# A change to a kernel

A Trainium2 kernel in raw Bass. Each change is traced through the code before it is run; then its result is given, and at the end why.

## The inputs

From the reference program:

~~~python
D_MODEL = 1024
BATCH = 1
SEQ = 256
DEPTH = 2
EPS = 1e-6
D_FF = 2816
CONV_WIDTH = 4
D_RG = D_MODEL // 2
RG_BLOCKS = 8
RG_C = 8.0
ML_HEADS = 4
D_ML = D_MODEL // 2
ML_HEAD_DIM = D_ML // ML_HEADS
ML_CHUNK = 128
D_AB_IN = 2 * D_RG + 4 * D_ML + 2 * ML_HEADS
NSA_HEADS = 16
NSA_GROUPS = 4
NSA_HEAD_DIM = 64
NSA_KV = NSA_GROUPS * NSA_HEAD_DIM
NSA_WIDTH = NSA_HEADS * NSA_HEAD_DIM
CMP_BLOCK = 32
CMP_STRIDE = 16
CMP_HIDDEN = 256
SEL_BLOCK = 64
SEL_TOPN = 8
WINDOW = 256
NSA_QBLOCK = 64
NSA_BRANCHES = 3
D_NSA_IN = NSA_WIDTH + 6 * NSA_KV + NSA_BRANCHES * NSA_HEADS
FORCED_SCORE = 1e6
N_EVEN = (DEPTH + 1) // 2
N_ODD = DEPTH // 2
PLE_DIM = 256
Q_BLOCK = 128
MLA_HEADS = 8
MLA_Q_LORA = 384
MLA_KV_LORA = 256
MLA_NOPE = 64
MLA_ROPE = 32
MLA_V = 64
MLA_QK = MLA_NOPE + MLA_ROPE
ROPE_THETA = 10000.0
GDN_HEADS = 4
GDN_DK = 128
GDN_DV = 128
GDN_CONV = 4
GDN_CHUNK = 64
GDN_KW = GDN_HEADS * GDN_DK
GDN_VW = GDN_HEADS * GDN_DV
GDN_CONV_CH = 2 * GDN_KW + GDN_VW
def setup_inputs(seed=0):
    out = dict(first_inputs(seed))
    for name, value in second_inputs(seed + 1).items():
        if name != "x":
            out[name + "_2"] = value
    return out
def setup_inputs(seed=0):
    import zlib
    import numpy as np
    out = dict(_drawn_inputs(seed))
    spreads = {}
    factors = {'rg_b_r': 8.0,
     'rg_b_i': 8.0,
     'ml_conv_b': 3.748,
     'ml_b_i': 200.0,
     'nsa_pe_k': 5.193,
     'nsa_k_b1': 8.0,
     'nsa_v_b1': 5.232,
     'nsa_b_gate': 2.873,
     'ln_ffn1_2': 3.174,
     'mla_q_a_norm_2': 8.0,
     'mla_kv_a_norm_2': 6.59,
     'mla_q_norm_2': 8.0,
     'mla_k_norm_2': 8.0,
     'gdn_out_norm_2': 10.957,
     'dsa_q_norm_2': 99.048,
     'dsa_k_norm_2': 31.201,
     'dsa_kidx_norm_2': 49.915,
     'ln_ffn2_2': 3.887,
     'ln_ple_2': 161.804}
    for name, (base, spread) in spreads.items():
        noise = np.random.default_rng([zlib.crc32(name.encode()), seed]).standard_normal(out[name].shape)
        drawn = base * np.exp(spread * noise) if base else spread * noise
        out[name] = jnp.asarray(drawn.astype(out[name].dtype))
    for name, factor in factors.items():
        out[name] = (out[name] * factor).astype(out[name].dtype)
    return out
~~~

## The kernel

This version passes the check below. Parts that the changes do not touch are left out, as marked.

~~~python
import numpy as np
import concourse.bass as bass
from concourse import mybir
from collections import namedtuple
from contextlib import ExitStack
F32 = mybir.dt.float32
I32 = mybir.dt.int32
R32 = mybir.dt.float32r
ALU = mybir.AluOpType
ACT = mybir.ActivationFunctionType
AX = mybir.AxisListType
MUL, ADD, SUB, MAX, MIN = ALU.mult, ALU.add, ALU.subtract, ALU.max, ALU.min
# ... lines 13 to 16 left out
NW = 20000
# ... lines 18 to 29 left out
    both = lambda r: plain(f"nsa_kw1.{r}", 1024) + plain(f"nsa_vw1.{r}", 1024)
# ... lines 31 to 52 left out
    at, out = 0, {}
# ... lines 54 to 59 left out
        self.at, self.sem, self.names = {}, {}, []
# ... lines 61 to 68 left out
    def wait_ge(self, *names):
        for name in names if self.e is not None else ():
            sem, val = self.b.at[name]
            if self.met.get(sem, 0) < val:
                self.met[sem] = val
                self.e.wait_ge(self.b.sem[sem], val)
# ... lines 75 to 79 left out
    def done(self, inst, inc, sem=None, by=1):
# ... lines 81 to 90 left out
    def tt(self, out, a, b, op, inc=None, back=1):
        self.hold(back)
        self.done(self.e and self.e.tensor_tensor(out, a, b, op), inc)
    def ts(self, out, a, s1, s2, op0, op1, inc=None, back=1):
        self.hold(back)
        if s2 is None:
            self.done(self.e and self.e.tensor_scalar(out, a, s1, None, op0), inc)
        else:
            self.done(self.e and self.e.tensor_scalar(out, a, s1, s2, op0, op1), inc)
    def stt(self, out, a, s, b, op0, op1, inc=None, back=1):
        self.hold(back)
        self.done(self.e and self.e.scalar_tensor_tensor(out, a, s, b, op0, op1), inc)
    def cp(self, out, a, inc=None, back=1):
        self.hold(back)
        self.done(self.e and self.e.tensor_copy(out, a), inc)
    def rec(self, out, a, inc=None, back=1):
        self.hold(back)
        self.done(self.e and self.e.reciprocal(out, a), inc)
    def red(self, out, a, op, inc=None, back=1, negate=False):
        self.hold(back)
        self.done(self.e and self.e.tensor_reduce(out, a, AX.X, op, negate=negate), inc)
    def scan(self, out, a, b, init, op0, op1, inc=None, back=1):
        self.hold(back)
        self.done(self.e and self.e.tensor_tensor_scan(out, a, b, init, op0, op1), inc)
    def sumsq(self, junk, a, acc, inc=None, back=1):
# ... lines 116 to 118 left out
    def least(self, out, a, b, scale, acc, inc=None, back=1):
# ... lines 120 to 122 left out
    def set(self, out, v, inc=None, back=1):
        self.hold(back)
        self.done(self.e and self.e.memset(out, v), inc)
    def max8(self, out, a, inc=None, back=1):
        self.hold(back)
        self.done(self.e and self.e.max(out, a), inc)
    def strike(self, out, m, a, v, inc=None, back=1):
# ... lines 130 to 133 left out
    def rsqrt1(self, y, x, t, inc=None):
        self.tt(t, y, y, MUL)
        self.stt(t, t, 0.5, x, MUL, MUL)
        self.stt(y, t, 1.5, y, SUB, MUL, inc=inc)
    def rsqrt2(self, y, x, t, inc=None):
# ... lines 139 to 141 left out
        self.stt(y, t, 5.0, y, ADD, MUL, inc=inc)
    def rsqrt(self, y, x, t, inc=None):
# ... lines 144 to 146 left out
    def dma(self, dst, src, sem, inc=None):
        self.done(self.e and self.e.dma_start(dst, src), inc, sem, 16)
class Scal(Lane):
    def act(self, out, a, f, inc=None, back=1, **kw):
        self.hold(back)
        self.done(self.e and self.e.activation(out, a, f, **kw), inc)
    def dma(self, dst, src, sem, inc=None):
        self.done(self.e and self.e.dma_start(dst, src), inc, sem, 16)
class Mats(Lane):
    def mm(self, out, l, r, start, stop, inc=None):
        inst = self.e and self.e.matmul(out, l, r, start=start, stop=stop)
        if inc is not None:
            self.done(inst, inc)
    def tr(self, out, a, ident, inc=None):
        inst = self.e and self.e.transpose(out, a, ident)
        if inc is not None:
            self.done(inst, inc)
    def mm3(self, out, lh, ll, rh, rl, start, stop, inc=None):
# ... lines 165 to 172 left out
        self.q, self.ends, self.before = list(range(len(self.aps))), [()] * len(self.aps), {}
    def take(self, use):
        k = self.q.pop(0)
        assert self.where.setdefault(use, k) == k, use
        self.before[use] = self.ends[k]
        return use
    def free(self, use):
        return self.before[use]
    def give(self, use, *ends):
        k = self.where[use]
        self.q.append(k)
        self.ends[k] = ends
# ... lines 185 to 187 left out
def build(nc, wts, vecs, rows4, rowb, cons, rgw, xin, out):
    ctx = ExitStack()
    with ctx:
# ... lines 191 to 204 left out
        ps = Banks([ctx.enter_context(nc.psum_tensor(f"ps{i}", [128, 512], F32))[:, :] for i in range(8)])
        book = Book()
        def v3(ap, a):
            return ap.rearrange("p (a b) -> p a b", a=a)
        def fl(ap):
            return ap.rearrange("p a b -> p (a b)")
        def over(ap, n, m):
            return ap.unsqueeze(1).to_broadcast([ap.shape[0], n, m])
# ... lines 213 to 217 left out
        XF = v3(work[:, 0:2048], 8)
# ... lines 219 to 221 left out
        hs = lambda h: slice(h * 128, h * 128 + 128)
        IDN, ONES, CAUS = con("ident"), con("ones"), con("caus")
# ... lines 224 to 229 left out
        def sm(n):
            a = fill["small"]
            fill["small"] = a + n
            assert a + n <= 1024, a + n
            return small[:, a:a + n]
# ... lines 235 to 240 left out
        NG, W2 = work[:, 18432:18816], work[:, 18816:19072]
# ... lines 242 to 249 left out
        def ahead(name, n=2):
            q = POS[name] + n
            return WHOLE[q] if q < len(WHOLE) else None
# ... lines 253 to 290 left out
        def hi(A, name, which=None):
# ... lines 292 to 299 left out
        def lo(E, name, which=None):
            for part in (parts(name) if which is None else which) if name else ():
                if part in parts(name) and f"{name}:lo{part}" not in E.mine and on_pool(name, part) == E.pool:
                    wh, wl, w = cut(name, part)
                    E.wait_ge(f"{name}:hi{part}")
                    E.tt(wl, w, wh.bitcast(F32), SUB, inc=f"{name}:lo{part}")
# ... lines 306 to 309 left out
        def cm_pe(P, piece, t, head=None, between=None):
# ... lines 311 to 326 left out
        def tms_pe(P, pieces, nk, n, t, between=None, head=None):
# ... lines 328 to 349 left out
        def tm_pe(P, use, w3, nk, n, src, *needs):
            for i in range(2):
                ps.take(f"{use}{i}")
                P.wait_ge(*needs, *ps.free(f"{use}{i}"))
                for kt in range(nk):
                    P.mm(ps[f"{use}{i}"][:, 0:n], src[:, kt, i * 128:i * 128 + 128], w3[:, kt, :], kt == 0, kt == nk - 1,
                         inc=f"{use}{i}" if kt == nk - 1 else None)
                ps.give(f"{use}{i}", f"{use}{i}.e")
# ... lines 358 to 360 left out
        def in_dve(V, t, q, src, back=1):
# ... lines 362 to 403 left out
        DG, RB = work[:, NW - 512:NW - 256], work[:, NW - 256:NW]
# ... lines 405 to 475 left out
            def act(A):
                norm.act(A)
                for n in range(2):
                    for i in range(2):
                        A.wait_ge(f"{t}.gx{i}{n}")
                        A.act(SQ4[:, n, i, :], quarter(n, i), ACT.Square, accum_out=n_s5[:, 2 * n + i:2 * n + i + 1],
                              inc=f"{t}.sq2" if n and i else None)
# ... lines 483 to 509 left out
        def row_pe(P, t, use=None):
# ... lines 511 to 515 left out
        def row_dve(V, t, use=None):
            V.wait_ge(f"{t}.rb")
            V.cp(RB, ps[use or f"{t}.rb"][:, 0:256], inc=f"{t}.rbe")
        def softplus_dve(V, t, step, dst, x, t1, t2, t3, inc=None):
# ... lines 520 to 924 left out
        def ab_mixer(prev):
# ... lines 926 to 940 left out
            TOT, HT = v3(at(16928, 1032), 8), at(17960, 1024)
# ... lines 942 to 1002 left out
            def gates_pe(P):
                P.wait_ge("ab.bd00", "ab.bd01", "ab.bd10", "ab.bd11")
                for c in range(4):
                    use = f"ab.rg{c}"
                    ps.take(use)
                    P.wait_ge(f"ab_x.{c // 2}.cv", *ps.free(use))
# ... lines 1009 to 1011 left out
            def kt_pe(P):
                ps.take("ab.kt")
                P.wait_ge("ab_k.0.si", "ab_k.1.si", *ps.free("ab.kt"))
# ... lines 1015 to 1017 left out
            def kq_pe(P, c):
                use = f"ab.kq{c}"
                ps.take(use)
                P.wait_ge("ab_q.0.si", "ab_q.1.si", *ps.free(use))
# ... lines 1022 to 1024 left out
            def two_heads_pe(P, use, end, f, *needs):
                for pr in range(2):
                    ps.take(f"{use}{pr}")
                    P.wait_ge(*needs, *ps.free(f"{use}{pr}"))
# ... lines 1029 to 1116 left out
            def taps_act(A, piece):
                XP, D, w, b, m, o = place[piece[:-2]]
                q = int(piece[-1])
                A.wait_ge(f"{piece}.e")
                for u in range(2):
                    c = 2 * q + u
                    A.act(D[:, c, :], XP[:, c, 4:260], ACT.Identity, scale=w[:, 3 * m + o + c:3 * m + o + c + 1], bias=b[:, o + c:o + c + 1],
                          inc=f"{piece}.di" if u else None, back=1 + u)
            def silu_of(A, piece):
                D = place[piece[:-2]][1]
                d = D[:, 2 * int(piece[-1]):2 * int(piece[-1]) + 2, :]
                A.wait_ge(f"{piece}.cv")
                A.act(d, d, ACT.Silu, inc=f"{piece}.si")
# ... lines 1130 to 1154 left out
            def act(A):
# ... lines 1156 to 1158 left out
                A.wait_ge("ab_if:ld")
# ... lines 1160 to 1215 left out
                for c in range(2):
                    for pr in range(2):
                        A.wait_ge(f"ab.tv{c}{pr}")
# ... lines 1219 to 1239 left out
            def rows_dve(V, piece, dst):
                V.wait_ge(piece)
                V.tt(dst, v3(ps[piece], 2), over(RB, 2, 256), MUL, inc=f"{piece}.e")
# ... lines 1243 to 1245 left out
            def taps_dve(V, piece):
                XP, D, w, _, m, o = place[piece[:-2]]
                q = int(piece[-1])
                V.wait_ge(f"{piece}.di")
                for k in range(3):
                    for u in range(2):
                        c = 2 * q + u
                        V.stt(D[:, c, :], XP[:, c, 1 + k:257 + k], w[:, k * m + o + c:k * m + o + c + 1], D[:, c, :], MUL, ADD,
                              inc=f"{piece}.cv" if k == 2 and u else None, back=2 if k or u else 1)
# ... lines 1255 to 1259 left out
            def dve(V):
# ... lines 1261 to 1291 left out
                V.wait_ge("ab_q.0.di")
# ... lines 1293 to 1303 left out
                V.wait_ge("ab_q.1.di")
# ... lines 1305 to 1390 left out
        def nsa_mixer(prev):
# ... lines 1392 to 1394 left out
            CK = [v3(buf(1024), 4), v3(buf(1024), 4)]
            CG = v3(buf(2048), 32)
            QT = v3(buf(2048), 8)
            HID, T1, HT = buf(240), buf(240), buf(256)
            HR = buf(480).rearrange("p (m a q) -> p m a q", m=2, a=2)
            KC = buf(60).rearrange("p (a e c) -> p a e c", a=2, e=2)
# ... lines 1401 to 1405 left out
            KS = [CK[n][:, 0:2, :] for n in range(2)]
# ... lines 1407 to 1425 left out
            def scores_pe(P, n):
# ... lines 1427 to 1429 left out
                P.wait_ge("nsa_k0.0.e", "nsa_k1.0.e", *ps.free(f"nsa.s{n}0"), *ps.free(f"nsa.s{n}1"))
# ... lines 1431 to 1474 left out
            def heads_pe(P):
# ... lines 1476 to 1509 left out
            def heads_act(A):
# ... lines 1511 to 1596 left out
            def compress_pe(P, r):
# ... lines 1598 to 1601 left out
                P.wait_ge(f"nsa_vw1.{r}:ld")
# ... lines 1603 to 1610 left out
            def block_keys_pe(P):
                ps.take("nsa.kc")
                P.wait_ge("nsa_w2:ld", "nsa.hid", *ps.free("nsa.kc"))
                for e in range(2):
                    for m in range(2):
# ... lines 1616 to 1630 stand in the diff
                for a in range(2):
# ... lines 1632 to 1635 left out
            def hidden_pe(P):
                ps.take("nsa.ht")
                P.wait_ge("nsa.hh.e", *ps.free("nsa.ht"))
                for m in range(2):
                    P.tr(ps["nsa.ht"][:, hs(m)], HT[:, hs(m)], IDN, inc="nsa.ht" if m else None)
                ps.give("nsa.ht", "nsa.ht.e")
            def pe(P):
                cm_pe(P, "nsa_c0", t, norm)
# ... lines 1644 to 1659 stand in the diff
            def act(A):
                norm.act(A)
                for piece in ("nsa_c0", "nsa_c1", "nsa_q0.0", "nsa_q0.1"):
                    hi(A, ahead(piece))
# ... lines 1664 to 1673 stand in the diff
                for i in range(2):
# ... lines 1675 to 1681 left out
            def scaled(V, piece, dst):
                V.wait_ge(piece)
                V.tt(dst, v3(ps[piece], 2), over(RB, 2, 256), MUL, inc=f"{piece}.e")
# ... lines 1685 to 1702 left out
            def gelu_dve(V):
                V.wait_ge("nsa.ht")
                for n in range(2):
                    V.tt(v3(HID[:, n * 120:n * 120 + 120], 2), v3(ps["nsa.ht"][:, 0:256], 2)[:, :, n * 64:n * 64 + 60],
                         each(vec("nsa_v_b1") if n else vec("nsa_k_b1"), 2, 60), ADD, inc="nsa.ht.e" if n else None, back=1 + n)
                V.tt(T1, HID, HID, MUL)
                V.ts(T1, T1, 0.044715, 1.0, MUL, ADD)
                V.tt(T1, T1, HID, MUL, inc="nsa.g1")
# ... lines 1711 to 1716 left out
            def dve(V):
# ... lines 1718 to 1724 left out
                spread_dve(V, 0)
# ... lines 1726 to 1736 stand in the diff
                for i in range(2):
                    V.wait_ge(f"nsa_gt{i}")
                    V.stt(GT[:, i, :], ps[f"nsa_gt{i}"][:, 0:48], n_r[:, i:i + 1], row("nsa_b_gate"), MUL, ADD, inc=f"nsa_gt{i}.e")
                for i in range(2):
# ... lines 1741 to 1758 stand in the diff
                          inc=f"nsa.cs{i}.e")
# ... lines 1760 to 1764 left out
                    V.tt(sx.rearrange("p (a r e) -> p a r e", a=2, r=4), sx.rearrange("p (a r e) -> p a r e", a=2, r=4),
# ... lines 1766 to 1772 stand in the diff
                    V.tt(v3(VC[0:120, a * 512:a * 512 + 512], 8), over(ps["nsa.vc"][0:120, a * 64:a * 64 + 64], 8, 64),
# ... lines 1774 to 1784 left out
        def even_mixer(prev):
# ... lines 1786 to 1797 left out
            QT, KT = v3(at(2048, 2048), 8), v3(at(4096, 2048), 8)
            Q3, K3, V3 = v3(at(7168, 1024), 4), v3(at(14336, 1024), 4), v3(at(15360, 1024), 4)
            KBG, VB, KD, XX, T = [two_(a) for a in (8192, 9216, 10240, 13312, 15360)]
            ATm, QKM, XB4, U, TB4, AM = [[at(a + 512 * i, 256) if a != 11264 else at(a + 256 * i, 256) for i in range(2)]
                                         for a in (11264, 12288, 13312, 12544, 13568, 16384)]
# ... lines 1803 to 1809 stand in the diff
            R = [at(1536, 256)[0:4, :], at(1792, 256)[0:4, :], at(16640, 256)[0:4, :]]
            CQ, CT, CK = v3(at(2048, 768), 2), v3(at(2816, 1280), 5), v3(at(5632, 512), 2)
# ... lines 1812 to 1818 left out
            GA, G, BE, g1, g2, g3 = [sm(8) for _ in range(6)]
            CE, EE = sm(16), sm(16)
            BR, KBC, KDC = [sm(8) for _ in range(3)]
# ... lines 1822 to 1824 left out
            RN = y20[:, 4:20]
            RK = RN[:, 8:16]
            st, sq, x8, y8, t8 = sm(24), sm(8), sm(8), sm(8), sm(8)
            cw = lambda n: (lambda kk, c: vec("gdn_conv_w_2")[:, kk * 12 + n * 4 + c:kk * 12 + n * 4 + c + 1])
            bdT = con("bdT")
            wq, wkv = v3(raw("ev_qup"), 3), v3(raw("ev_kvup"), 2)
            place = {"ev_gk": (K3, 1), "ev_gq": (Q3, 0), "ev_gv": (V3, 2)}
# ... lines 1832 to 1838 stand in the diff
                                 fin=(OY[:, h // 2, :], f"ev.ot{h // 2}") if h % 2 else None))
            def kv_pe(P):
# ... lines 1841 to 1843 left out
                for kts in (range(2), range(2, 4), range(4, 8)):
                    for i in range(2):
                        P.wait_ge(*ps.free(f"ev.kv{i}"))
# ... lines 1847 to 1867 left out
            def sums_pe(P, n):
                D = KSQ if n else QSQ
                if n:
                    ps.take("ev.dr")
                    P.wait_ge(*ps.free("ev.dr"))
                P.wait_ge(f"ev.sq{n}", "par.hot")
                for h in range(4):
                    k = 4 * n + h
                    P.mm(ps["ev.dr"][0:8, 0:256], hot[:, 7 - k:15 - k], D[:, h * 256:h * 256 + 256], k == 4, k == 3,
                         inc="ev.dr" if k == 3 else None)
                if not n:
                    ps.give("ev.dr", "ev.drc")
            def sums_turn_pe(P):
                ps.take("ev.dn")
                P.wait_ge("ev.drc", *ps.free("ev.dn"))
                for i in range(2):
                    P.tr(ps["ev.dn"][:, i * 8:i * 8 + 8], SR[:, hs(i)], IDN[0:8, 0:8], inc="ev.dn" if i else None)
                ps.give("ev.dn", "ev.dne")
# ... lines 1886 to 1894 left out
            def four_pe(P, use, end, f, *needs):
                ps.take(use)
# ... lines 1897 to 1903 stand in the diff
# ... lines 1904 to 1912 left out
            def decay_pe(P):
                for i in range(2):
# ... lines 1915 to 1922 stand in the diff
                blocks_pe(P, f"ev.qk{i}", f"ev.qkm{i}", lambda h, e, r, c: (tok(K3, h, e), tok(Q3, h, e)), "ev_gq.0.si", "ev_gq.1.si")
# ... lines 1924 to 1930 left out
            def strength_pe(P, i):
# ... lines 1932 to 1946 stand in the diff
                        blocks_pe(P, f"ev.am0{i}", f"ev.tt1{i}", lambda h, e, r, c: (AM[i][r, c], IDN[r, r]), f"ev.lv0{i}")
# ... lines 1948 to 1956 left out
            def solved_pe(P, i):
                for use in (f"ev.uv{i}", f"ev.kw{i}0", f"ev.kw{i}1"):
                    ps.take(use)
                P.wait_ge(f"ev.ut6{i}", f"ev.ve{i}", *ps.free(f"ev.uv{i}"))
# ... lines 1961 to 1964 left out
                P.wait_ge(f"ev.ke{i}", *ps.free(f"ev.kw{i}0"), *ps.free(f"ev.kw{i}1"))
# ... lines 1966 to 1970 left out
                for e in range(2):
                    ps.give(f"ev.kw{i}{e}", f"ev.wt{i}{e}")
# ... lines 1973 to 1978 stand in the diff
# ... lines 1979 to 1994 left out
            def chunk_pe(P, n):
# ... lines 1996 to 2008 left out
                if n:
                    P.wait_ge(f"ev.qg{i}")
                    for h in range(4):
# ... lines 2012 to 2017 stand in the diff
# ... lines 2018 to 2021 left out
            def back_pe(P, n, i, js=range(4)):
# ... lines 2023 to 2029 left out
                if 3 in js:
# ... lines 2031 to 2040 stand in the diff
                consts_pe(P)
                cm_pe(P, "ev_gk.1", t)
# ... lines 2043 to 2045 left out
                cm_pe(P, "ev_gv.0", t)
# ... lines 2047 to 2053 stand in the diff
                        ps.take(use)
                        P.wait_ge("ev_kvup:ld", "ev.ct4", *ps.free(use))
# ... lines 2056 to 2062 left out
                for i in range(2):
                    for hf in range(2):
                        use = f"ev.qu{i}{hf}"
                        ps.take(use)
                        P.wait_ge("ev_qup:ld", "ev.ct2", *ps.free(use))
                        for kt in range(3):
                            P.mm(ps[use][:, 0:384], CT[:, kt, hs(i)], wq[:, kt, hf * 384:hf * 384 + 384], kt == 0, kt == 2,
                                 inc=("ev_qup" if i and hf else use) if kt == 2 else None)
# ... lines 2071 to 2078 stand in the diff
                    solved_pe(P, i)
# ... lines 2080 to 2094 left out
                for i in range(2):
                    for n in range(2):
                        if n and i and t in follow:
                            back_pe(P, n, i, range(1))
                            follow[t].pe(P, 0)
# ... lines 2100 to 2112 stand in the diff
                A.wait_ge(f"{piece}.cv")
                A.act(d, d, ACT.Silu, inc=f"{piece}.si")
            def level_act(A, lv):
                for i in range(2):
# ... lines 2117 to 2147 stand in the diff
                    A.act(VB[i][:, hs(h)], ps[f"ev.bo{i}"][:, hs(h)], ACT.Square, scale=QS[:, i * 4 + h:i * 4 + h + 1],
# ... lines 2149 to 2152 left out
            def gate_act(A, q):
                A.wait_ge(f"ev_z.{q}.e")
# ... lines 2155 to 2158 left out
            def gate_columns_act(A):
                A.wait_ge("ev_ab:ld", gone(ahead("ev_kv", -2), 2))
                A.act(kv_wide(WH)[:, :, 288:296], v3(raw("ev_ab"), 8), ACT.Copy, inc="ev_ab:hi")
                hi(A, "ev_kv", (2,))
            def act(A):
# ... lines 2164 to 2188 left out
                A.wait_ge("ev_gk.0.si", "ev_gk.1.si")
# ... lines 2190 to 2199 left out
                A.wait_ge("ev_gq.0.si", "ev_gq.1.si")
# ... lines 2201 to 2208 left out
                for i in range(2):
                    A.wait_ge(f"ev.g{i}")
                    for h in range(4):
# ... lines 2212 to 2221 stand in the diff
                        b3 = v3(ps[f"ev.ku{i}{hf}"], 4)
# ... lines 2223 to 2227 left out
                    A.act(v3(SQK, 8), KR[:, i, :, 0:64], ACT.Square, inc=f"ev.s21{i}")
# ... lines 2229 to 2235 stand in the diff
                    for hf in range(2):
                        A.wait_ge("ev_qup" if i and hf else f"ev.qu{i}{hf}")
                        A.act(QR[:, i, 4 * hf:4 * hf + 4, :], v3(ps[f"ev.qu{i}{hf}"][:, 0:384], 4), ACT.Copy, scale=y20[:, i:i + 1],
# ... lines 2239 to 2245 stand in the diff
                        A.wait_ge(f"ev.kw{i}{e}")
                        A.act(WT[i][:, e * 256:e * 256 + 256], ps[f"ev.kw{i}{e}"][:, 0:256], ACT.Copy, inc=f"ev.wt{i}{e}", back=1 + e)
# ... lines 2248 to 2261 left out
                last_act(A, t)
# ... lines 2263 to 2269 stand in the diff
                V.wait_ge(f"{piece}.di")
                for k in range(3):
                    for u in range(2):
                        c = 2 * q + u
                        V.stt(D[:, c, :], XP[:, c, 1 + k:257 + k], cw(n)(k, c), D[:, c, :], MUL, ADD,
                              inc=f"{piece}.cv" if k == 2 and u else None, back=2 if k or u else 1)
            def level_dve(V, lv):
                for i in range(2):
                    if lv < 5:
                        V.wait_ge(f"ev.ux{lv}{i}")
                        V.tt(TB4[i], TB4[i], ps[f"ev.ux{lv}{i}"][:, 0:256], SUB, inc=f"ev.tt{lv + 1}{i}")
# ... lines 2281 to 2286 stand in the diff
                        V.tt(v3(U[i], 4), over(ID, 4, 64), v3(AM[i], 4), SUB, inc=f"ev.ut1{i}")
                        V.wait_ge(f"ev.am0{i}")
# ... lines 2289 to 2298 stand in the diff
                V.cp(v3(GL[i], 2), b[:, :, 63:128:64].rearrange("p h e -> p e h"))
# ... lines 2300 to 2318 left out
            def gate_dve(V, q):
                V.wait_ge(f"ev_z.{q}")
# ... lines 2321 to 2346 left out
            def dve(V):
# ... lines 2348 to 2373 left out
                V.wait_ge("ev_gk.0.di")
# ... lines 2375 to 2377 left out
                V.wait_ge("ev_gk.1.di")
# ... lines 2379 to 2384 left out
                V.wait_ge("ev_gq.0.di")
                rows_dve(V, "ev_gv.0")
# ... lines 2387 to 2393 stand in the diff
                V.ts(x20[:, 0:2], s4[:, 0:2], ROOT / 384, ROOT * EPS, MUL, ADD)
                V.ts(x20[:, 2:4], s4[:, 2:4], ROOT / 256, ROOT * EPS, MUL, ADD, back=2)
                V.wait_ge("ev.dn")
                V.ts(x20[:, 4:20].rearrange("p (n i h) -> p n i h", n=2, i=2),
# ... lines 2398 to 2407 stand in the diff
                        c = slice(64 * h, 64 * h + 64)
                        V.stt(XB4[i][:, c], XB4[i][:, c], RK[:, i * 4 + h:i * 4 + h + 1], BD, MUL, MUL, back=4 if h else 1)
# ... lines 2410 to 2437 left out
                V.ts(RQK[:, qq], RQK[:, qq], -(96.0 ** -0.5), None, MUL, None, inc="ev.rq")
# ... lines 2439 to 2444 stand in the diff
                    V.cp(T[i], ps[f"ev.uv{i}"], inc=f"ev.uu{i}")
# ... lines 2446 to 2498 left out
        def odd_mixer(prev):
# ... lines 2500 to 2504 left out
            MK, SC, WK, RL = buf(384), buf(384), buf(384), v3(buf(3072), 8)
            KT, VV, QT, SQ, DK = v3(buf(512), 2), v3(buf(512), 2), v3(buf(2048), 8), buf(2560), buf(512)
# ... lines 2507 to 2514 left out
            jobs = []
            for h in range(8):
                jobs.append(dict(q=lambda i, h=h: QT[:, h, i * 128:i * 128 + 128], k=KT[:, h // 4, :], needs=("od.kn", f"{TILES[h // 2]}.e"),
                                 vw=(), sc=lambda i, h=h: RN[:, i * 10 + h:i * 10 + h + 1], mask=MK, gate=None,
# ... lines 2519 to 2558 left out
            def sums_pe(P, use, tiles, first=True):
                if first:
                    ps.take(use)
                P.wait_ge(f"{tiles}.e", *ps.free(use))
                j0 = TILES.index(tiles) * 2
                for j in (j0, j0 + 1):
                    for i in range(2):
                        P.mm(ps[use][:, i * 10 + j:i * 10 + j + 1], SQ[:, j * 256 + i * 128:j * 256 + i * 128 + 128], con("one1"), True,
                             True, inc=f"{tiles}.s" if i and j > j0 else None)
            def between(P, piece):
# ... lines 2569 to 2583 left out
            def added_pe(P, n, i):
                wi, use = v3(raw("pl_i_1"), 2), f"pl1.pi{n}{i}"
                ps.take(use)
                P.wait_ge("pl_p_1:ld", "pl_i_1:ld", *ps.free(use))
# ... lines 2588 to 2641 left out
            def act(A):
                A.wait_ge("od_kx:ld")
# ... lines 2644 to 2765 left out
        def ple(t, li, prev):
# ... lines 2767 to 2771 left out
            def pe(P):
# ... lines 2773 to 2777 left out
                for n in range(2):
                    for i in range(2):
# ... lines 2780 to 2783 left out
                        P.wait_ge("pl_p_0:ld", "pl_i_0:ld", *ps.free(use))
# ... lines 2785 to 2789 left out
            def act(A):
                norm.act(A)
                for n in range(2):
                    hi(A, ahead(gate(n)[0]))
                    if n == 0:
                        hi(A, ahead(gate(n)[1]))
                    for i in range(2):
                        last = gate(n)[1]
                        A.wait_ge(last if i else f"{last}:i0", f"{t}.nh")
                        A.act(TH[:, n, i, :], ps[f"{last}/{i}"], ACT.Tanh, scale=n_h[:, i:i + 1], inc=f"{last}.e{i}")
# ... lines 2800 to 2961 left out
def _layout(inp):
    D = 1024
# ... lines 2964 to 2998 left out
    o["nsa_q0"], o["nsa_q1"] = [tiles(wq[:, 0:512])], [tiles(wq[:, 512:1024])]
# ... lines 3000 to 3011 left out
    o["ev_gq"], o["ev_gk"], o["ev_gv"] = [tiles(w[:, 672:1184])], [tiles(w[:, 1184:1696])], [tiles(w[:, 1696:2208])]
    o["ev_z"], o["ev_ab"] = [tiles(w[:, 2208:2720])], [flat(kp(w[:, 2720:2728]))]
# ... lines 3014 to 3022 left out
    at = 0
# ... lines 3024 to 3088 left out
~~~

## The check

Each version is built for the chip and then run in the instruction-level simulator with its race detector on. The run must end, and the outputs must be finite and agree with the reference within bounds. A version can fail by a data race, a semaphore race, a deadlock, NaN or inf, wrong values, a read of memory that it has not written, or a refusal by the build. The simulator fills memory that was never written with NaN and refuses most reads of bytes that still belong to an earlier tile. The race detector takes semaphore waits and drains, with what follows from them, as order. Queue order serves between TensorE's matmuls and transposes, except in the row-tile case below; on another engine it does not order a compute instruction's write after an earlier compute instruction's read, whatever the distance. It also counts as data races, when nothing orders them, two engines on one PSUM bank and 32-partition quadrant, reads included; two matmuls from different row tiles of one tiling mode into one bank and quadrant; and two Pool instructions in which different Q7 cores both read or both write the same 16 partitions, the cores being counted from each operand's start partition. A wait on an engine's compute instruction covers its earlier compute instructions. Most reads of SBUF or PSUM bytes last written under another tensor's name are refused, padding included.

## Change 1, to the kernel above

~~~diff
--- before.py
+++ after.py
@@ -1616,15 +1616,14 @@
                         P.mm(ps["nsa.kc"][64 * e:64 * e + 64, 0:60], w4[:, 0, m, :], HID[:, m * 60:m * 60 + 60], m == 0, m == 1,
                              inc="nsa.kc" if e and m else None)
                 ps.give("nsa.kc", "nsa.kc.e")
-            def block_scores_pe(P):
-                for i in range(2):
-                    use = f"nsa.cs{i}"
-                    ps.take(use)
-                    P.wait_ge("nsa_q1.1.e", "nsa.kc.e", *ps.free(use))
-                    for q in range(8):
-                        P.mm(ps[use][:, q * 30:q * 30 + 30], QT[:, q, hs(i)], KC[:, q // 4, :, :].rearrange("p e c -> p (e c)"), True, True,
-                             inc=use if q == 7 else None)
-                    ps.give(use, f"{use}.e")
+            def block_scores_pe(P, i):
+                use = f"nsa.cs{i}"
+                ps.take(use)
+                P.wait_ge("nsa_q1.1.e", "nsa.kc.e", *ps.free(use))
+                for q in range(8):
+                    P.mm(ps[use][:, q * 30:q * 30 + 30], QT[:, q, hs(i)], KC[:, q // 4, :, :].rearrange("p e c -> p (e c)"), True, True,
+                         inc=use if q == 7 else None)
+                ps.give(use, f"{use}.e")
             def block_values_pe(P):
                 ps.take("nsa.vc")
                 P.wait_ge("nsa.hr", *ps.free("nsa.vc"))
@@ -1644,16 +1643,16 @@
                 cm_pe(P, "nsa_c1", t, between=lambda P: row_pe(P, t))
                 cm_pe(P, "nsa_q0.0", t)
                 cm_pe(P, "nsa_q0.1", t)
-                compress_pe(P, 0)
-                cm_pe(P, "nsa_q1.0", t)
+                cm_pe(P, "nsa_q1.0", t, between=lambda P: compress_pe(P, 0))
                 compress_pe(P, 1)
+                tm_pe(P, "nsa_gt", v3(NG, 8), 8, 48, XF, "nsa_gt:ld", "nsa.xf")
                 compress_pe(P, 2)
-                tm_pe(P, "nsa_gt", v3(NG, 8), 8, 48, XF, "nsa_gt:ld", "nsa.xf")
-                cm_pe(P, "nsa_q1.1", t)
-                compress_pe(P, 3)
-                cm_pe(P, "nsa_k0.0", t, between=hidden_pe)
+                cm_pe(P, "nsa_q1.1", t, between=lambda P: compress_pe(P, 3))
+                hidden_pe(P)
+                cm_pe(P, "nsa_k0.0", t)
                 block_keys_pe(P)
-                cm_pe(P, "nsa_k1.0", t, between=block_scores_pe)
+                cm_pe(P, "nsa_k1.0", t, between=lambda P: block_scores_pe(P, 0))
+                block_scores_pe(P, 1)
                 block_values_pe(P)
                 values_pe(P, 0, 0)
                 heads_pe(P)
@@ -1664,10 +1663,10 @@
                 for i in range(2):
                     A.wait_ge(f"nsa_gt{i}.e")
                     A.act(GT[:, i, :], GT[:, i, :], ACT.Tanh, scale=0.5, inc=f"nsa.gt{i}")
+                A.wait_ge("nsa_kw1.3")
+                A.act(HT, ps["nsa.hh"][:, 0:256], ACT.Copy, inc="nsa.hh.e")
                 hi(A, ahead("nsa_q1.0"))
                 hi(A, ahead("nsa_q1.1"))
-                A.wait_ge("nsa_kw1.3")
-                A.act(HT, ps["nsa.hh"][:, 0:256], ACT.Copy, inc="nsa.hh.e")
                 A.wait_ge("nsa.g1")
                 A.act(T1, T1, ACT.Tanh, scale=GELU, inc="nsa.g2")
                 hi(A, ahead("nsa_k0.0"))
@@ -1726,11 +1725,11 @@
                 lo(V, ahead("nsa_c1"))
                 gather_dve(V, 0)
                 spread_dve(V, 1)
+                lo(V, ahead("nsa_q0.0"))
                 gather_dve(V, 1)
+                scaled(V, "nsa_q0.0", QT[:, 0:2, :])
                 V.set(KC, 0.0)
                 V.red(BM, v3(IDN[:, 0:120], 8), ADD)
-                scaled(V, "nsa_q0.0", QT[:, 0:2, :])
-                lo(V, ahead("nsa_q0.0"))
                 scaled(V, "nsa_q0.1", QT[:, 2:4, :])
                 lo(V, ahead("nsa_q0.1"))
                 scaled(V, "nsa_q1.0", QT[:, 4:6, :])
@@ -1741,18 +1740,21 @@
                     V.wait_ge(f"nsa.gt{i}")
                     V.ts(GT[:, i, :], GT[:, i, :], 1.0, 0.5, ADD, MUL)
                 lo(V, ahead("nsa_q1.0"))
+                gelu_dve(V)
                 scaled(V, "nsa_q1.1", QT[:, 6:8, :])
-                lo(V, ahead("nsa_q1.1"))
-                gelu_dve(V)
                 hidden_dve(V)
-                scaled(V, "nsa_k0.0", KS[0])
+                lo(V, ahead("nsa_q1.1"), (0,))
                 V.wait_ge("nsa.kc")
                 kc = ps["nsa.kc"][:, 0:60].rearrange("p (a e c) -> p a e c", a=2, e=2)
                 for e in range(2):
                     r = slice(64 * e, 64 * e + 64)
                     V.cp(KC[r, :, e, :], kc[r, :, e, :], inc="nsa.kc.e" if e else None, back=1 + e)
+                lo(V, ahead("nsa_q1.1"), (1,))
+                scaled(V, "nsa_k0.0", KS[0])
                 lo(V, ahead("nsa_k0.0"))
                 for i in range(2):
+                    if i:
+                        scaled(V, "nsa_k1.0", KS[1])
                     pc = v3(PC[:, i, :], 16)
                     V.wait_ge(f"nsa.cs{i}")
                     V.stt(pc, v3(ps[f"nsa.cs{i}"][:, 0:240], 16), 0.125, over(con("cmneg")[:, i * 15:i * 15 + 15], 16, 15), MUL, ADD,
@@ -1766,7 +1768,6 @@
                          GT[:, i, 0:48:3].rearrange("p (a e r) -> p a r e", a=2, e=2), MUL)
                     V.tt(pc, pc, each(sx, 16, 15), MUL)
                     V.tt(pc, pc, over(con("cm01")[:, i * 15:i * 15 + 15], 16, 15), MUL, inc=f"nsa.pc{i}")
-                scaled(V, "nsa_k1.0", KS[1])
                 lo(V, ahead("nsa_k1.0"), (0,))
                 V.wait_ge("nsa_w2")
                 for a in range(2):
@@ -1803,7 +1804,8 @@
             LEV, BD, ID = v3(con("lev"), 6), con("bd2"), con("id2")
             WT, S_ = two_(2048), at(3072, 512)
             SZ, ZZ = v3(at(4096, 1024), 4), at(5120, 1024)
-            XP = v3(at(16384, 1040), 4)
+            XP, XG = v3(at(16384, 1040), 4), v3(at(10496, 520), 2)
+            VH, BV = at(9216, 1024), sm(8)
             KSQ, QSQ = at(8192, 1024), at(9216, 1024)
             SM, PT = v3(at(17408, 1152), 3), v3(at(18560, 768), 2)
             QR, KR = at(17792, 1536).rearrange("p (i h d) -> p i h d", i=2, h=8), at(0, 1536).rearrange("p (i h d) -> p i h d", i=2, h=8)
@@ -1832,7 +1834,7 @@
             cos, sin = v3(con("cos"), 2), v3(con("sin"), 2)
             jobs = []
             for h in range(8):
-                jobs.append(dict(q=lambda i, h=h: QT[0:96, h, hs(i)], k=KT[0:96, h, :], needs=("ev.qt1", "ev.kt1"), vw=("ev.rq",),
+                jobs.append(dict(q=lambda i, h=h: QT[0:96, h, hs(i)], k=KT[0:96, h, :], needs=(f"ev.qt1{h // 4}", f"ev.kt1{h // 4}"), vw=("ev.rq",),
                                  sc=lambda i, h=h: RQK[:, i * 8 + h:i * 8 + h + 1], mask=CAUS, gate=None,
                                  v=lambda kt, h=h: VT[:, kt, h, :], ow=(), bank=f"ev.O{h // 2}",
                                  rows=slice(64 * (h % 2), 64 * (h % 2) + 64), open=h % 2 == 0, pre=None, start=True, stop=True,
@@ -1897,7 +1899,7 @@
                 P.wait_ge(*needs, *ps.free(use))
                 for h in range(4):
                     f(ps[use][:, hs(h)], h, use if h == 3 else None)
-                ps.give(use, end)
+                ps.give(use, *((end,) if isinstance(end, str) else end))
             def blocks_pe(P, use, end, f, *needs):
                 ps.take(use)
                 P.wait_ge(*needs, *ps.free(use))
@@ -1915,8 +1917,8 @@
                     blocks_cast_pe(P, f"ev.g{i}", R[0], i, f"ev.gx{i}", "ev.r0")
             def turn4_pe(P, n, i):
                 D = (K3, V3)[n]
-                four_pe(P, f"ev.t{'kv'[n]}{i}", f"ev.{'kv'[n]}e{i}", lambda o, h, inc: P.tr(o, D[:, h, hs(i)], IDN, inc),
-                        *((f"ev_g{'kv'[n]}.{q}.si" for q in range(2))))
+                four_pe(P, f"ev.t{'kv'[n]}{i}", f"ev.ve{i}" if n else (f"ev.ke{i}", f"ev.kd{i}"), lambda o, h, inc: P.tr(o, D[:, h, hs(i)], IDN, inc),
+                        *(("ev.vsi",) if n else ("ev_gk.0.si", "ev_gk.1.si")))
             def inner_pe(P, i):
                 tok = lambda D, h, e: D[:, h, i * 128 + 64 * e:i * 128 + 64 * e + 64]
                 blocks_pe(P, f"ev.k2{i}", f"ev.at{i}", lambda h, e, r, c: (tok(K3, h, e), tok(K3, h, e)))
@@ -1932,15 +1934,15 @@
                 blocks_cast_pe(P, f"ev.b{i}", R[1], i, f"ev.b{i}.e", "ev.r1")
             def reach_pe(P, i):
                 cast_pe(P, f"ev.e{i}", R[2][:, hs(i)], f"ev.qg{i}", "ev.r2")
-            def heads_pe(P, name, D):
-                for i in range(2):
-                    for q in range(2):
+            def heads_pe(P, name, D, qs=range(2)):
+                for q in qs:
+                    for i in range(2):
                         use = f"ev.{name}{i}{q}.t"
                         ps.take(use)
                         P.wait_ge(f"ev.kr{i}" if name == "kt" else f"ev.qr{i}", *ps.free(use))
                         for u in range(4):
                             P.tr(ps[use][0:96, hs(u)], D[:, i, 4 * q + u, :], IDN, inc=use if u == 3 else None)
-                        ps.give(use, f"ev.{name}{i}{q}" if i + q < 2 else f"ev.{name}1")
+                        ps.give(use, f"ev.{name}{i}{q}")
             def level_pe(P, lv, step):
                 for i in range(2):
                     if lv == 0:
@@ -1973,6 +1975,7 @@
             def side_pe(P, n):
                 if n == 0:
                     level_pe(P, 0, 0)
+                    heads_pe(P, "qt", QR, (1,))
                 elif n <= 10:
                     level_pe(P, (n + 1) // 2, (n + 1) % 2)
                 if n in (5, 9):
@@ -2012,6 +2015,7 @@
                         P.mm(ps[f"ev.bo{i}"][r, hs(h)], Q3[:, h, i * 128 + 64 * e:i * 128 + 64 * e + 64], S_[:, hs(h)], h == 0, False)
                 P.wait_ge(f"ev.vn{n}", f"ev.qkm{i}")
                 if n < 3:
+                    P.wait_ge(f"ev.kd{i}")
                     four_pe(P, f"ev.ks{n}", f"ev.st{n}",
                             lambda o, h, inc: P.mm(o, KD[i][r, hs(h)], XX[i][r, hs(h)], True, True, inc))
                 for h in range(4):
@@ -2031,10 +2035,6 @@
                     ps.give(use, f"{t}.x{i}{n}")
             def results_pe(P, i):
                 four_pe(P, f"ev.oy{i}", f"ev.oye{i}", lambda o, h, inc: P.tr(o, KBG[i][:, hs(h)], IDN, inc), f"ev.on{i}")
-            def second_pe(P):
-                sums_pe(P, 0)
-                decay_pe(P)
-                sums_turn_pe(P)
             def pe(P):
                 kv_pe(P)
                 cm_pe(P, "ev_gk.0", t, between=lambda P: row_pe(P, t))
@@ -2047,7 +2047,9 @@
                 sums_pe(P, 1)
                 latents_pe(P)
                 rows_pe(P)
-                cm_pe(P, "ev_gv.1", t, between=second_pe)
+                sums_pe(P, 0)
+                decay_pe(P)
+                sums_turn_pe(P)
                 for i in range(2):
                     for hf in range(2):
                         use = f"ev.ku{i}{hf}"
@@ -2071,8 +2073,8 @@
                         ps.give(use, f"{use}.e")
                 for i in range(2):
                     strength_pe(P, i)
-                heads_pe(P, "kt", KR)
-                heads_pe(P, "qt", QR)
+                cm_pe(P, "ev_gv.1", t, between=lambda P: heads_pe(P, "kt", KR))
+                heads_pe(P, "qt", QR, (0,))
                 att_pe(P, t, jobs, 3, SM, PT, side_pe)
                 gate_pe(P, 0, 0)
                 for i in range(2):
@@ -2100,13 +2102,16 @@
                             back_pe(P, n, i, range(1, 4))
                         else:
                             back_pe(P, n, i)
+            def spread(piece):
+                q = int(piece[-1])
+                return XG if piece == "ev_gv.1" else XP[:, 2 * q:2 * q + 2, :]
             def taps_act(A, piece):
                 D, n = place[piece[:-2]]
                 q = int(piece[-1])
                 A.wait_ge(f"{piece}.e")
                 for u in range(2):
                     c = 2 * q + u
-                    A.act(D[:, c, :], XP[:, c, 4:260], ACT.Copy, scale=cw(n)(3, c), inc=f"{piece}.di" if u else None, back=1 + u)
+                    A.act(D[:, c, :], spread(piece)[:, u, 4:260], ACT.Copy, scale=cw(n)(3, c), inc=f"{piece}.di" if u else None, back=1 + u)
             def silu_of(A, piece):
                 D, _ = place[piece[:-2]]
                 d = D[:, 2 * int(piece[-1]):2 * int(piece[-1]) + 2, :]
@@ -2117,31 +2122,35 @@
                     A.wait_ge(f"ev.am{lv}{i}", f"ev.qkm{i}")
                     A.act(XB4[i], ps[f"ev.am{lv}{i}"][:, 0:256], ACT.Copy, inc=f"ev.xx{lv}{i}")
             def side_act(A, n):
+                if n == 0:
+                    heads_act(A, "qt", QT, (1,))
                 if n <= 10 and n % 2:
                     level_act(A, (n + 1) // 2)
                 if n in (1, 3, 5, 7):
                     hi(A, f"ev_z.{n // 4}", (n // 2 % 2,))
+                if n == 4:
+                    A.wait_ge("ev_gv.0.cv", "ev_gv.1.cv")
+                    A.act(VH, fl(V3), ACT.Tanh, scale=0.5, inc="ev.vth")
                 if n >= 7:
                     (values4_act if n % 2 == 0 else keys4_act)(A, (n - 7) // 2)
             def keys4_act(A, i):
                 A.wait_ge(f"ev.tk{i}", "ev.kbc")
                 for h in range(4):
-                    A.act(KBG[i][:, hs(h)], ps[f"ev.tk{i}"][:, hs(h)], ACT.Copy, scale=KBC[:, i * 4 + h:i * 4 + h + 1], back=8 if h else 1)
-                    A.act(KD[i][:, hs(h)], ps[f"ev.tk{i}"][:, hs(h)], ACT.Copy, scale=KDC[:, i * 4 + h:i * 4 + h + 1],
-                          inc=f"ev.ke{i}" if h == 3 else None, back=8)
+                    A.act(KBG[i][:, hs(h)], ps[f"ev.tk{i}"][:, hs(h)], ACT.Copy, scale=KBC[:, i * 4 + h:i * 4 + h + 1],
+                          inc=f"ev.ke{i}" if h == 3 else None, back=8 if h else 1)
             def values4_act(A, i):
-                A.wait_ge(f"ev.tv{i}")
+                A.wait_ge(f"ev.tv{i}", "ev.bv")
                 for h in range(4):
-                    A.act(VB[i][:, hs(h)], ps[f"ev.tv{i}"][:, hs(h)], ACT.Copy, scale=BE[:, i * 4 + h:i * 4 + h + 1],
+                    A.act(VB[i][:, hs(h)], ps[f"ev.tv{i}"][:, hs(h)], ACT.Copy, scale=BV[:, i * 4 + h:i * 4 + h + 1],
                           inc=f"ev.ve{i}" if h == 3 else None, back=8)
-            def heads_act(A, name, DT):
-                for i in range(2):
-                    for q in range(2):
+            def heads_act(A, name, DT, qs=range(2)):
+                for q in qs:
+                    for i in range(2):
                         use = f"ev.{name}{i}{q}.t"
                         kw = dict(scale=GC[0:96, :]) if name == "kt" else {}
                         A.wait_ge(use)
                         A.act(DT[0:96, 4 * q:4 * q + 4, hs(i)], v3(ps[use][0:96, :], 4), ACT.Copy,
-                              inc=f"ev.{name}{i}{q}" if i + q < 2 else f"ev.{name}1", **kw)
+                              inc=f"ev.{name}{i}{q}", **kw)
             def result_act(A, i):
                 A.wait_ge(f"ev.bo{i}")
                 for h in range(4):
@@ -2212,10 +2221,8 @@
                         c = slice(64 * h, 64 * h + 64)
                         A.act(XB4[i][:, c], ps[f"ev.g{i}"][:, c], ACT.Relu, scale=-1.0, bias=CE[:, i * 4 + h:i * 4 + h + 1],
                               inc=f"ev.gx{i}" if h == 3 else None, back=4 if h else 1)
-                silu_of(A, "ev_gv.0")
                 for i in range(2):
                     A.act(XB4[i], XB4[i], ACT.Exp, scale=-1.0, inc=f"ev.xe{i}")
-                taps_act(A, "ev_gv.1")
                 A.wait_ge("ev.y20")
                 for i in range(2):
                     for hf in range(2):
@@ -2229,7 +2236,7 @@
                 A.wait_ge("ev.bt")
                 A.act(GC[0:96, :], ps["ev.bt"][0:96, 256:257], ACT.Copy)
                 A.act(R[1], ps["ev.bt"][0:4, 0:256], ACT.Copy, inc="ev.r1")
-                silu_of(A, "ev_gv.1")
+                A.wait_ge("ev_gv.0.cv")
                 A.act(EE, CE, ACT.Exp, inc="ev.ee")
                 A.act(R[2], R[0], ACT.Exp, inc="ev.r2")
                 for i in range(2):
@@ -2239,7 +2246,7 @@
                               inc=f"ev.qu{i}{hf}.e", back=2)
                     A.act(v3(SQQ[i], 8), QR[:, i, :, :], ACT.Square, inc=f"ev.s20{i}")
                 heads_act(A, "kt", KT)
-                heads_act(A, "qt", QT)
+                heads_act(A, "qt", QT, (0,))
                 att_act(A, t, jobs, 3, SM, PT, st, side_act)
                 for i in range(2):
                     for e in range(2):
@@ -2263,7 +2270,17 @@
             def rows_dve(V, piece):
                 q = int(piece[-1])
                 V.wait_ge(piece)
-                V.tt(XP[:, 2 * q:2 * q + 2, 4:260], v3(ps[piece], 2), over(RB, 2, 256), MUL, inc=f"{piece}.e")
+                V.tt(spread(piece)[:, :, 4:260], v3(ps[piece], 2), over(RB, 2, 256), MUL, inc=f"{piece}.e")
+            def last_taps_dve(V, u):
+                V.ts(V3[:, 2 + u, :], XG[:, u, 4:260], cw(2)(3, 2 + u), None, MUL, None)
+                for k in range(3):
+                    V.stt(V3[:, 2 + u, :], XG[:, u, 1 + k:257 + k], cw(2)(k, 2 + u), V3[:, 2 + u, :], MUL, ADD,
+                          inc="ev_gv.1.cv" if k == 2 and u else None)
+            def keys4_dve(V, i):
+                V.wait_ge(f"ev.tk{i}")
+                for h in range(4):
+                    V.ts(KD[i][:, hs(h)], ps[f"ev.tk{i}"][:, hs(h)], KDC[:, i * 4 + h:i * 4 + h + 1], None, MUL, None,
+                         inc=f"ev.kd{i}" if h == 3 else None, back=4 if h else 1)
             def taps_dve(V, piece):
                 D, n = place[piece[:-2]]
                 q = int(piece[-1])
@@ -2281,6 +2298,8 @@
                     V.wait_ge(f"ev.xu{lv}{i}")
                     V.tt(U[i], U[i], ps[f"ev.xu{lv}{i}"][:, 0:256], SUB, inc=f"ev.ut{lv + 1}{i}", back=2 if lv < 5 else 1)
             def side_dve(V, n):
+                if n in (8, 10):
+                    keys4_dve(V, n // 2 - 4)
                 if n == 0:
                     for i in range(2):
                         V.wait_ge(f"ev.lv0{i}")
@@ -2289,10 +2308,17 @@
                         V.tt(v3(TB4[i], 4), over(ID, 4, 64), v3(ps[f"ev.am0{i}"][:, 0:256], 4), SUB, inc=f"ev.tt1{i}", back=2)
                 elif n <= 10 and n % 2 == 0:
                     level_dve(V, n // 2)
-                if n in (2, 4, 6, 8):
-                    lo(V, f"ev_z.{(n - 1) // 4}", ((n - 1) // 2 % 2,))
+                if n == 3:
+                    last_taps_dve(V, 1)
+                if n in (2, 4):
+                    lo(V, "ev_z.0", (n // 4,))
+                if n == 6:
+                    V.wait_ge("ev.vth")
+                    V.stt(fl(V3), VH, 1.0, fl(V3), ADD, MUL, inc="ev.vsi")
                 if n in (5, 9):
                     reach_dve(V, n // 9)
+                if n in (9, 10):
+                    lo(V, "ev_z.1", (n - 9,))
             def reach_dve(V, i):
                 q3, b = Q3[:, :, hs(i)], v3(ps[f"ev.e{i}"], 4)
                 V.wait_ge(f"ev.e{i}")
@@ -2387,7 +2413,6 @@
                 V.wait_ge("ev.gc")
                 V.cp(CE[:, 0:8], ps["ev.gc"][:, 0:8])
                 V.stt(CE[:, 8:16], ps["ev.gc"][:, 8:16], 64.0, CE[:, 0:8], MUL, SUB, inc="ev.ce")
-                taps_dve(V, "ev_gv.0")
                 V.wait_ge("ev.dr")
                 V.cp(SR, ps["ev.dr"][0:8, 0:256], inc="ev.drc")
                 V.wait_ge("ev.lat", "ev.spe")
@@ -2398,10 +2423,9 @@
                      ps["ev.dn"][:, 0:16].rearrange("p (i n h) -> p n i h", i=2, n=2), ROOT, ROOT * EPS, MUL, ADD, inc="ev.dne", back=3)
                 V.rsqrt(y20, x20, t20, inc="ev.y20")
                 V.tt(BR, BE, RK, MUL, inc="ev.br")
-                V.wait_ge("ev_gq.1.di")
-                rows_dve(V, "ev_gv.1")
+                taps_dve(V, "ev_gv.0")
                 V.ts(QS, RN[:, 0:8], 128.0 ** -0.5, None, MUL, None)
-                taps_dve(V, "ev_gv.1")
+                V.ts(BV, BE, 0.5, None, MUL, None, inc="ev.bv", back=2)
                 for i in range(2):
                     V.wait_ge(f"ev.xe{i}", "ct2")
                     for h in range(4):
@@ -2439,6 +2463,9 @@
                 V.wait_ge("ev.ee")
                 V.tt(KDC, EE[:, 8:16], RK, MUL)
                 V.tt(KBC, BR, EE[:, 0:8], MUL, inc="ev.kbc")
+                V.set(XG[:, :, 0:4], 0.0)
+                rows_dve(V, "ev_gv.1")
+                last_taps_dve(V, 0)
                 att_dve(V, t, jobs, 3, SM, st, side_dve)
                 for i in range(2):
                     V.wait_ge(f"ev.uv{i}")
~~~

### Trace

1. Hunks in order.
- `block_scores_pe` takes `i`; one bank `nsa.cs{i}` per call.
- NSA `pe`: compress, `tm_pe`, `hidden_pe` and `block_scores_pe` reordered; bank take order changes.
- NSA `act`: the `HT` copy moves ahead of two `hi` calls.
- NSA `dve` (three hunks): `lo`, `scaled` and `gelu_dve` reordered.
- New buffers `XG` at 10496 (520 words), `VH` at 9216 (1024 words), `BV` (8 words of `small`).
- `jobs` needs become `ev.qt1{h//4}`, `ev.kt1{h//4}`.
- `four_pe` accepts several ends; `turn4_pe` ends the `ev.tk{i}` bank on `ev.ke{i}` and `ev.kd{i}`, and the V turn needs `ev.vsi`.
- `heads_pe` and `heads_act` loop q outside i; "qt" q=1 moves into side step 0.
- `chunk_pe` gains a wait on `ev.kd{i}`.
- `second_pe` is inlined; `ev_gv.1` moves later on TensorE.
- `taps_act` and `rows_dve` use `spread`.
- `side_act`: Tanh into `VH` at n=4; the `KD` write leaves `keys4_act`; `values4_act` uses `BV`.
- Even `act`: two `silu_of` and one `taps_act` removed; wait on `ev_gv.0.cv` added.
- New `last_taps_dve`, `keys4_dve`; `side_dve` and even `dve` reordered.

2. The riskiest move is `KD` from ScalarE to VectorE. Before, `keys4_act` read `ps[f"ev.tk{i}"]` eight times on ScalarE alone. Now ScalarE runs `A.act(KBG[i][:, hs(h)], ps[f"ev.tk{i}"][:, hs(h)], ...)` and VectorE runs `V.ts(KD[i][:, hs(h)], ps[f"ev.tk{i}"][:, hs(h)], ...)`. `turn4_pe` fills the whole bank through `hs(h)` for h=0..3, 512 fp32 columns, on all 128 partitions. Both readers therefore cover the same bank and all four quadrants. The Trainium skill, "PSUM — Partial Sum Buffer", states that two engines on one bank and quadrant collide even when both only read, and the check counts this as a data race. One reader must be ordered after the other.

3. ScalarE side: `if n >= 7: (values4_act if n % 2 == 0 else keys4_act)(A, (n - 7) // 2)`. n=7 gives keys i=0, n=8 values 0, n=9 keys i=1, n=10 values 1. `keys4_act` waits `ev.tk{i}` and `ev.kbc`. `ev.kbc` is raised by VectorE before `att_dve`, so it says nothing about `keys4_dve`. The fourth copy raises `ev.ke{i}`.

4. VectorE side: `if n in (8, 10): keys4_dve(V, n // 2 - 4)`. n=8 gives i=0, n=10 gives i=1. The call is the first statement of `side_dve`, ahead of `level_dve`. Its only wait on another engine is `V.wait_ge(f"ev.tk{i}")`, a TensorE increment. `ev.ke{i}` is not waited for.

5. Does an earlier VectorE wait reach ScalarE's step 7 indirectly? The ScalarE waits in earlier `side_dve` steps: n=6 waits `ev.vth`, raised at ScalarE step 4; `lo(V, "ev_z.0", (0,))` at n=2 waits `ev_z.0:hi0`, raised at step 1; `lo(V, "ev_z.0", (1,))` at n=4 waits `ev_z.0:hi1`, raised at step 3. `level_dve(V, 3)` at n=6 waits `ev.ux3{i}` and `ev.xu3{i}`, TensorE work that can depend on `ev.xx3{i}` from ScalarE step 5 at most. None reaches step 7.

6. The removed block matters here. The old line `if n in (2, 4, 6, 8): lo(V, f"ev_z.{(n - 1) // 4}", ...)` at n=8 waited `ev_z.1:hi1`, raised at step 7 but before `keys4_act` in that step. It now runs at n=10 after `keys4_dve`, so it orders nothing for this pair. `level_dve(V, 4)` at n=8 and `level_dve(V, 5)` at n=10 also follow `keys4_dve`. For i=1, step 9 on VectorE holds `reach_dve`, which waits on TensorE's `ev.e1`, and `lo(V, "ev_z.1", (0,))`, which waits `hi0` from step 5. Neither covers `ev.ke1`.

7. The bodies of `att_dve` and `att_act` are left out. A softmax wait between side steps could reach a ScalarE instruction issued after `side_act(A, 7)`. Where the side call sits within each job is not printed. On the printed lines, both engines are released by the same `ev.tk{i}` and nothing separates them. The reverse order is also absent: `keys4_act` does not wait `ev.kd{i}`. The two-ended `ps.give` orders only the next TensorE writer of that bank.

8. `KD` readers. `chunk_pe` waits `ev.kd{i}` for n<3 before the `ev.ks{n}` matmuls. `KDC` is written on VectorE before `ev.kbc`, and `self.hold(back)` of the next instruction makes VectorE wait for that write, ahead of `keys4_dve`. That pair is closed.

9. `XG` spans words 10496..11015; `KD` from `two_(10240)` spans about 10240..11263, so they overlap. `last_taps_dve(V, 1)` reads `XG` at step 3 and `keys4_dve` writes `KD` at steps 8 and 10 on the same engine. ScalarE waits `ev_gv.1.cv` at step 4, and VectorE waits `ev.vth` at step 6, which orders the write after the read. `V.set(XG[:, :, 0:4], 0.0)` covers columns 1..3, and `rows_dve` writes 4:260 before the taps read. What occupied these words earlier is left out.

10. `VH` spans 9216..10239, shared with `QSQ`, `SQQ[1]`, `SQT` and `VB`. `QSQ` is read by `sums_pe(P, 0)`; `ev.dr` is waited on VectorE before `ev_gv.1.cv`, which ScalarE waits at step 4. `VB` is written at steps 8 and 10 after `ev.tv{i}`, which needs `ev.vsi`, the increment of the instruction that reads `VH`. Both ends are ordered.

11. Values. (tanh(x/2)+1)·x equals 2·silu(x), and `BV = 0.5·BE` restores the factor in `values4_act`. `V3[:, 2+u]` gets tap 3 and then taps 0..2 with `cw(2)(k, 2+u)`, matching the old c=2q+u for q=1. `fl(V3)` is 4×256 = 1024, equal to `VH`.

12. `XP` at 16384..17423 overlaps `SM` (17408), `R[2]` (16640) and `AM`. `taps_dve(V, "ev_gv.0")` is now its last reader. The added `A.wait_ge("ev_gv.0.cv")` precedes the write of `R[2]`, replacing the wait lost with `silu_of`. The dropped `V.wait_ge("ev_gq.1.di")` guarded a write to `XP` that now goes to `XG`.

13. Head names. `ev.qt10`, `ev.qt11`, `ev.kt10` and `ev.kt11` are raised at i=1 of each q, after i=0 on ScalarE. Jobs h≥4 need `ev.qt11`, produced at side step 0 on both engines. `cm_pe` for `ev_gv.1` holds its bank until `ev_gv.1.e`, raised before `att_dve`, so the printed lines form no cycle there.

14. NSA. VectorE now runs `gelu_dve` (waits `nsa.ht`) before `scaled("nsa_q1.1")`. TensorE issues `hidden_pe` straight after `nsa_q1.1`, needing `nsa.hh.e`. ScalarE raises it before `hi(A, ahead("nsa_q1.0"))`, after `nsa_kw1.3` and `nsa_gt{i}.e`. `nsa_q1.1` needs the split from `ahead("nsa_q0.1")`, which is earlier. `nsa.kc` follows `nsa_k0.0`, whose `lo` precedes `gelu_dve`. `nsa.cs0` lies inside `nsa_k1.0`, whose two `lo` parts surround `nsa.kc.e`; `scaled("nsa_k1.0")` precedes the wait on `nsa.cs1`. The order is consistent as printed, though the free-bank waits depend on omitted code.

15. Weighing. Values, names and the SBUF overlaps close on quoted waits. A deadlock from the new bank order is possible but not shown. The open item is bank `ev.tk0`, read by ScalarE at side step 7 and by VectorE at step 8 with no printed wait between them, and `ev.tk1` likewise at steps 9 and 10. The forecast is a PSUM bank conflict reported as a data race, unless a wait in the omitted attention loop happens to order the pair.

Verdict before the run: it fails with a data race (chance of passing: 40 in 100).

### Result

The version failed with a data race.

~~~text
PsumBankConflict: PSUM bank conflict (core 0): Activation READ(ps4) and the earlier DVE READ(ps4) both use PSUM bank 4, partitions 0-31, and nothing orders them: the earlier instruction is DVE instruction #1791 and engine Activation is only synchronized with DVE instructions through #1782.
Prior Instruction I-23321 : DVE TensorScalarPtr out=[dt.float32@work_set+10624:[[20000, 128], [1, 128]]] in=[dt.float32@ps4_set+384:[[512, 128], [1, 128]], dt.float32@small_set+480:[[1024, 128], [1, 1]]] op0=AluOpType.mult reverse0=False op1=AluOpType.bypass reverse1=False apply_transpose=False is_tensor_scalar_addr=False is_scalar_tensor_tensor=False is_tensor_tensor_scan=False negate_second_output=False  update:S[vector_done]++1
Current Instruction I-17136 : ACT Activation wait:S[scalar_done]>=1254 out=[dt.float32@work_set+8192:[[20000, 128], [1, 128]]] in=[dt.float32@ps4_set:[[512, 128], [1, 128]], 0, dt.float32@small_set+469:[[1024, 128], [1, 1]], 0] func=ActivationFunctionType.Copy  update:S[scalar_done]++1
~~~

## Trying a fix

Step 4 found it. DVE #1791 is `keys4_dve`'s fourth copy: `KD[0]` at 10240+384, from `ps4_set+384`. The Activation read is `keys4_act`'s first copy, into `KBG[0]` at 8192, synchronized only through #1782. The missing wait on `ev.ke{i}` covers `ev.tk0` and `ev.tk1`.

~~~diff
--- before.py
+++ after.py
@@ -2278,5 +2278,5 @@
                           inc="ev_gv.1.cv" if k == 2 and u else None)
             def keys4_dve(V, i):
-                V.wait_ge(f"ev.tk{i}")
+                V.wait_ge(f"ev.ke{i}")
                 for h in range(4):
                     V.ts(KD[i][:, hs(h)], ps[f"ev.tk{i}"][:, hs(h)], KDC[:, i * 4 + h:i * 4 + h + 1], None, MUL, None,
~~~

`ev.ke{i}` follows ScalarE's four reads, which themselves follow `ev.tk{i}`, so both the turn and the other reader precede VectorE. The risk is a cycle. For i=0, `keys4_act` needs VectorE only through #1782, before the four copies #1788 to #1791, so none closes; i=1 likely has the same shape. A later fault, hidden until now, is the larger doubt. Chance of passing: 80 in 100.

The patched version passed the check.

The run confirms that the patch suffices in the simulator; the patched version was not run on a chip. It cures the fault by putting VectorE's reads of each `ev.tk{i}` bank after ScalarE's; what VectorE issues after them in that side step waits as well. `KD` stays on VectorE. The likely shape for i=1 rests on left-out loops; the pass shows no cycle there. The other place, a wait on `ev.kd{i}` in `keys4_act`, is untried.

## Why change 1 failed

The rule is in the message and in the Trainium skill, "PSUM — Partial Sum Buffer": two engines on one bank and quadrant collide, reads included, disjoint columns too. In the passing kernel both copies ran on ScalarE, so the bank had one reader. A chip would be harmed whenever the reads overlap: that page reports an error status and mostly wrong read data (not run on a chip).

The trace in hindsight. Step 4 decided it, with step 2 giving the rule; both hold. Step 7 rested on the omitted attention loops; the message settles that they do not order the pair for i=0, and shows VectorE reading first, the direction step 7 noted as unguarded by `ev.kd{i}`. The `ev.tk1` pair is not reported, but its printed lines are just as open, and the same patch covers it. Steps 9, 10 and 14 leaned on left-out layouts and bank waits. The patched version keeps those lines and passes, so the possible deadlock from the new bank order did not arise in the simulator.

To carry over. When part of a PSUM evacuation moves to a second engine, check that one engine's accesses to that bank and quadrant are ordered after the other's last one, by a wait or by a chain of waits. A shared wait on the TensorE producer releases both together and orders nothing between them.
